# A change to a kernel

A Trainium2 kernel in Tile. Each change is traced through the code before it is run; then its result is given, and at the end why.

## The inputs

From the reference program:

~~~python
D_MODEL = 1024
BATCH = 1
SEQ = 512
DEPTH = 1
N_HEADS = 16
HEAD_DIM = 64
N_KV = 4
HPG = N_HEADS // N_KV
ATTN_DIM = N_HEADS * HEAD_DIM
KV_DIM = N_KV * HEAD_DIM
CMP_BLOCK = 32
CMP_STRIDE = 16
CMP_HIDDEN = 256
SEL_BLOCK = 64
N_SEL = 16
WINDOW = 512
Q_BLOCK = 128
FORCE_BONUS = 1e4
LRU_WIDTH = 1024
LRU_BLOCKS = 16
LRU_BW = LRU_WIDTH // LRU_BLOCKS
CONV_W = 4
LRU_C = 8.0
D_FF = -(-8 * D_MODEL // 768) * 256
IN_DIM = ATTN_DIM + 6 * KV_DIM + 3 * N_HEADS + 2 * LRU_WIDTH + 2 * D_MODEL
EPS = 1e-6
kernel_name = "hybrid_nsa_rglru_gated_block"
~~~

The reference program's inputs, by name, type and shape:

~~~text
x: float32 [1, 512, 1024]
norm1_g: float32 [1, 1024]
w_in: float32 [1, 1024, 6704]
q_norm_g: float32 [1, 64]
k_norm_g: float32 [1, 3, 64]
cmp_pos_k: float32 [1, 32, 64]
cmp_w1_k: float32 [1, 32, 64, 256]
cmp_b1_k: float32 [1, 256]
cmp_w2_k: float32 [1, 256, 64]
cmp_b2_k: float32 [1, 64]
cmp_pos_v: float32 [1, 32, 64]
cmp_w1_v: float32 [1, 32, 64, 256]
cmp_b1_v: float32 [1, 256]
cmp_w2_v: float32 [1, 256, 64]
cmp_b2_v: float32 [1, 64]
conv_w: float32 [1, 4, 1, 1024]
conv_b: float32 [1, 1024]
lru_wa: float32 [1, 16, 64, 64]
lru_ba: float32 [1, 1024]
lru_wi: float32 [1, 16, 64, 64]
lru_bi: float32 [1, 1024]
lru_lambda: float32 [1, 1024]
w_o_attn: float32 [1, 1024, 1024]
w_o_lru: float32 [1, 1024, 1024]
w_out: float32 [1, 1024, 1024]
norm2_g: float32 [1, 1024]
w_gate: float32 [1, 1024, 2816]
w_up: float32 [1, 1024, 2816]
w_down: float32 [1, 2816, 1024]
~~~

## The kernel

This version passes the check below. Parts that the changes do not touch are left out, as marked.

~~~python
import math
from contextlib import ExitStack
import concourse.bass as bass
import concourse.tile as tile
from concourse import mybir
from concourse._compat import with_exitstack
from concourse.masks import make_identity
F32 = mybir.dt.float32
F32R = mybir.dt.float32r
I32 = mybir.dt.int32
AF = mybir.ActivationFunctionType
OP = mybir.AluOpType
AX = mybir.AxisListType
PSUM = bass.MemoryType.PSUM
DRAM = bass.MemoryType.DRAM
P = 128
T = 512
D = 1024
NT = T // P
KT = D // P
NH = 16
NKV = 4
HD = 64
FF = 2816
FT = FF // P
NCMP = 31
BIG = 1e32
TAIL = 16.0
FILL_RATE = 2.55
EPS = 1e-6
C_LRUX = 2608
C_LRUG = 3632
C_MERGE = 4656
V_N1, V_N2, V_CW, V_CB, V_BA, V_BI, V_LAM, V_QG, V_KG, V_PK, V_PV = (
    0, 8, 16, 48, 56, 64, 72, 80, 81, 84, 100)
NVEC = 116
def cm(name, c0):
    return ("cols", name, ((c0, c0 + P),), 0, KT)
def cols(name, ranges, k0, nk):
    return ("cols", name, ranges, k0, nk)
K_COLS = ((1536, 1792), (2048, 2304))
V_COLS = ((1792, 2048),)
VG_COLS = ((2304, 2608),)
N_EARLY = 6
def w1_after(c):
    return [c] if c < 4 else [2 * c - 4, 2 * c - 3]
def weight_chunks():
    L = []
    L += [cm("w_in", C_LRUG), cm("w_in", C_LRUX), cm("w_in", C_LRUG + P)]
    L += [("diag", "lru_wa"), ("diag", "lru_wi"), cm("w_in", C_LRUX + P)]
    for c in range(2, 8):
        L += [cm("w_in", C_LRUG + P * c), cm("w_in", C_LRUX + P * c)]
    L += [("w2",)]
    L += [cm("w_in", 1024 + P * c) for c in range(4)]
    for c in range(N_EARLY):
        L += [cm("w_in", C_MERGE + P * c)]
        L += [("w1", "cmp_w1_" + "kv"[j // 4], j % 4) for j in w1_after(c)]
    L += [cols("w_in", K_COLS, 2 * c, 2) for c in range(4)]
    for h in range(2):
        L += [cols("w_in", ((512 * h, 512 * h + 512),), 2 * c, 2) for c in range(4)]
    L += [cols("w_in", V_COLS, 4 * c, 4) for c in range(2)]
    L += [cols("w_in", VG_COLS, 3 * c, min(3, 8 - 3 * c)) for c in range(3)]
# ... lines 63 to 69 stand in the diff
        L += [cols("w_down", ((512 * h, 512 * h + 512),), 2 * c, 2) for c in range(FT // 2)]
    return L
def chunk_cols(key):
    if key[0] == "cols":
        return key[4] * sum(b - a for a, b in key[2])
    return 256 if key[0] == "w2" else 1024
@with_exitstack
def hybrid_block_kernel(ctx: ExitStack, tc: tile.TileContext, x: bass.AP, wpk: bass.AP,
                        vecs: bass.AP, rows: bass.AP, out: bass.AP):
    nc = tc.nc
    act, dve, pool, pe = nc.scalar, nc.vector, nc.gpsimd, nc.tensor
    ctx.enter_context(tc.manual_schedule())
    def open_pool(**kw):
        es = ExitStack()
        return es.enter_context(tc.tile_pool(reuse_waits="tile", **kw)), es
    def f(ap):
        return ap.bitcast(F32)
    const, _ = open_pool(name="const", bufs=1)
    ctx.enter_context(_)
    dram = ctx.enter_context(tc.tile_pool(name="spill", bufs=1, space=DRAM))
# ... lines 90 to 110 stand in the diff
                self.loaded += 1
        def cut_steps(self, upto, on_hi=None, on_lo=None, n_steps=1):
            while self.cut_ <= min(upto, self.stop - 1):
                i = self.cut_
                self.load(i)
                n = chunk_cols(keys[i])
                pool_ = self.pools[i % len(self.pools)]
                if keys[i][0] == "w2":
                    hi, lo = [self.pools[1].tile([P, n], F32R, tag=m, name=m, bufs=1) for m in ("w2h", "w2l")]
                else:
                    hi = pool_.tile([P, 1024], F32R, tag="hi", name="whi")[:, :n]
                    lo = pool_.tile([P, 1024], F32R, tag="lo", name="wlo")[:, :n]
                raw = self.raw.pop(i)
                self.parts[i] = (hi, lo)
                self.cut_ += 1
                for c in range(n_steps):
                    sl = slice(c * n // n_steps, (c + 1) * n // n_steps)
                    (on_hi or act.copy)(hi[:, sl], raw[:, sl])
                    yield
                    eng = on_lo or self.los[i % len(self.los)]
                    eng.tensor_tensor(out=lo[:, sl], in0=raw[:, sl], in1=f(hi[:, sl]), op=OP.subtract)
                    yield
        def cut(self, upto, **kw):
            for _ in self.cut_steps(upto, **kw):
                pass
        def get(self, key, k, ahead=1):
            i = self.used
            assert keys[i] == key, (keys[i], key)
            self.used += 1
            self.cut(i + ahead)
            self.load(i + ahead + 2)
            hi, lo = self.parts.pop(i)
            return [w.rearrange("p (k c) -> p k c", k=k) for w in (hi, lo)]
    W = Weights()
    def split(hi, lo, src):
        act.copy(hi, src)
        dve.tensor_tensor(out=lo, in0=src, in1=f(hi), op=OP.subtract)
    def split_scaled(hi, lo, src, g):
        act.activation(hi, src, AF.Copy, scale=g)
        dve.scalar_tensor_tensor(lo, src, g, f(hi), op0=OP.mult, op1=OP.subtract)
    def mm3(acc, a, b, start, stop):
        ah, al = a
        bh, bl = b
        pe.matmul(acc, lhsT=ah, rhs=bh, start=start, stop=False)
        pe.matmul(acc, lhsT=ah, rhs=bl, start=False, stop=False)
        pe.matmul(acc, lhsT=al, rhs=bh, start=False, stop=stop)
    def rsqrt_col(y, ss, scale, pool_, v0=None, w0=-0.5 * EPS):
        w = pool_.tile([P, 1], F32, tag="rcw", name="rcw")
        a = pool_.tile([P, 1], F32, tag="rca", name="rca")
        act.activation(a, ss, AF.Sqrt, bias=eps if v0 is None else v0, scale=scale)
        dve.tensor_scalar(w, ss, -0.5 * scale, w0, op0=OP.mult, op1=OP.add)
        dve.reciprocal(y, a)
        dve.tensor_scalar(a, y, y, w, op0=OP.mult, op1=OP.mult)
        dve.tensor_scalar(y, a, 1.5, y, op0=OP.add, op1=OP.mult)
    def rsqrt(y, ss, scale, n, pool_):
        v = pool_.tile([P, n], F32, tag="rsv", name="rsv")
        a = pool_.tile([P, n], F32, tag="rsa", name="rsa")
        act.activation(a, ss, AF.Sqrt, bias=eps, scale=scale)
        dve.tensor_scalar(v, ss, scale, EPS, op0=OP.mult, op1=OP.add)
# ... lines 170 to 172 left out
        dve.scalar_tensor_tensor(y, a, 1.5, y, op0=OP.add, op1=OP.mult)
    def square_sum(src, dump, pool_):
        ss = pool_.tile([P, 1], F32, tag="nss", name="nss")
        act.activation(dump, src, AF.Square, accum_out=ss)
        return ss
    ps, ps_es = open_pool(name="ps", bufs=1, space=PSUM)
    PS = {"dense": 4, "s": 2, "t": 2}
    def bank(tag):
        return ps.tile([P, 512], F32, tag=tag, name="ps_" + tag, bufs=PS[tag])
    lru, lru_es = open_pool(name="lru", bufs=1)
    stage2, _ = open_pool(name="stage2", bufs=2, side="right")
    ctx.enter_context(_)
    stage, stage_es = open_pool(name="stage", bufs=3, side="right")
    five = (stage2, stage, stage, stage2, stage)
    W.stage(five, (stage2,), (dve,))
    xa, xa_es = open_pool(name="xa", bufs=2, side="right")
    xs = [xa.tile([P, D], F32, tag="x", name="xt", bufs=4) for _ in range(NT)]
# ... lines 190 to 196 left out
    W.load(0)
    load_x(2)
    W.load(1)
    load_x(3)
    ident = const.tile([P, P], F32, name="ident")
    make_identity(nc, ident)
# ... lines 203 to 211 left out
    hT = [(hpool.tile([P, T], F32R, tag="h", name="hth"), hpool.tile([P, T], F32R, tag="h", name="htl"))
          for _ in range(KT)]
    xn = lru.tile([P, NT, D], F32, tag="m", name="xn")
    def norm1_rows(t):
        y = xa.tile([P, 1], F32, tag="nsy", name="nsy")
        rsqrt_col(y, square_sum(xs[t], xn[:, t, :], xa), 1.0 / D, xa)
        dve.tensor_scalar(xn[:, t, :], xs[t], y, None, op0=OP.mult)
    def norm1_t(h):
        sl = slice(2 * h * P, 2 * h * P + 2 * P)
        for k in range(KT):
            pt = bank("t" if k % 2 else "s")[:, :2 * P]
            for j in range(2):
                pe.transpose(pt[:, j * P:(j + 1) * P], xn[:, 2 * h + j, k * P:(k + 1) * P], ident)
            split_scaled(hT[k][0][:, sl], hT[k][1][:, sl], pt, vec[:, V_N1 + k:V_N1 + k + 1])
    def mm_cm(acc, w, acts, sl=slice(0, T), between=None):
        wh, wl = w
        for k in range(KT):
            if between and k == KT // 2:
                between()
            mm3(acc[:, sl], (wh[:, k, :], wl[:, k, :]), [m[:, sl] for m in acts[k]], k == 0, k == KT - 1)
    def proj_cm(key, acts=None, tag="dense", **kw):
        w = W.get(key, KT, **kw)
        acc = bank(tag)
        mm_cm(acc, w, acts or hT)
        return acc
    lru_d = dram.tile([8, P, T], F32, name="lru_d")
    mg_d = dram.tile([16, P, T], F32, name="mg_d")
# ... lines 239 to 244 left out
    def lru_consts():
# ... lines 246 to 252 left out
        dve.tensor_scalar(s, e, 2.0, None, op0=OP.add)
# ... lines 254 to 258 left out
        for k in range(7, 0, -1):
            dve.scalar_tensor_tensor(pz, pz, 1.0 / (2 * k + 1), s2, op0=OP.add, op1=OP.mult)
        dve.scalar_tensor_tensor(pz, pz, 1.0, s, op0=OP.add, op1=OP.mult)
        dve.tensor_scalar(e, lam, -1.0, 0.0, op0=OP.mult, op1=OP.max)
        dve.scalar_tensor_tensor(pz, pz, 2.0, e, op0=OP.mult, op1=OP.add)
# ... lines 264 to 266 left out
    cd = const.tile([P, NT, 32], F32, name="cd")
    valid = const.tile([P, NT], F32, name="valid")
    live = {}
    def lru_conv(c, acc):
        xb, xc = lt(n=T + 3), lt()
        pool.memset(xb[:, 0:3], 0.0)
        act.copy(xb[:, 3:T + 3], acc)
        cw = [vec[:, V_CW + 8 * j + c:V_CW + 8 * j + c + 1] for j in range(4)]
        dve.tensor_scalar(xc, xb[:, 0:T], cw[0], vec[:, V_CB + c:V_CB + c + 1], op0=OP.mult, op1=OP.add)
        for j in range(1, 4):
            dve.scalar_tensor_tensor(xc, xb[:, j:j + T], cw[j], xc, op0=OP.mult, op1=OP.add)
        live[c] = xc
    def lru_parts(c):
        xch, xcl = lt(F32R), lt(F32R)
        split(xch, xcl, live[c])
        live[c] = (live[c], xch, xcl)
    def lru_gates(c):
        xc, xch, xcl = live[c]
        pr, pi = bank("s"), bank("s")
        mm3(pr, (wa[0][:, c, :], wa[1][:, c, :]), (xch, xcl), True, True)
        mm3(pi, (wi[0][:, c, :], wi[1][:, c, :]), (xch, xcl), True, True)
        live[c] = (xc, pr, pi)
    def lru_coeffs(c):
        xc, pr, pi = live.pop(c)
# ... lines 291 to 296 left out
        pool.tensor_scalar(nd, t_, 0.25, -0.25, op0=OP.mult, op1=OP.add)
        pool.tensor_scalar(e1, e1, math.exp(TAIL), 1.0, op0=OP.mult, op1=OP.add)
        dve.tensor_tensor(out=tv[:, c, :], in0=i, in1=xc, op=OP.mult)
        dve.tensor_tensor(out=nd, in0=e1, in1=nd, op=OP.mult)
        dve.scalar_tensor_tensor(nd, nd, 1.0, e1, op0=OP.add, op1=OP.mult)
        dve.scalar_tensor_tensor(av[:, c, :], t_, 1.0, nd, op0=OP.add, op1=OP.mult)
        dve.tensor_tensor(out=tv[:, c, :], in0=tv[:, c, :], in1=nd, op=OP.mult)
    def lru_scan(c):
        pool.tensor_tensor(out=tv[:, c, :], in0=tv[:, c, :], in1=mv[:, c, :], op=OP.mult)
        hs = live[c] = lt()
        dve.tensor_tensor_scan(hs, av[:, c, :], tv[:, c, :], 0.0, op0=OP.mult, op1=OP.add)
    def lru_out(c):
        lr = lt()
        pool.tensor_tensor(out=lr, in0=live.pop(c), in1=gg[:, c, :], op=OP.mult)
        nc.sync.dma_start(lru_d[c], lr)
    lo_half, hi_half = slice(0, 2 * P), slice(2 * P, T)
    acc3 = [bank("dense") for _ in range(3)]
    norm1_rows(0)
    norm1_rows(1)
    W.cut(0, on_lo=pool)
    norm1_t(0)
    first = [W.get(cm("w_in", C_LRUG), KT, ahead=0)]
    W.cut(1)
    norm1_rows(2)
    first.append(W.get(cm("w_in", C_LRUX), KT, ahead=0))
    norm1_rows(3)
    W.cut(2)
    consts = lru_consts()
    next(consts)
    first.append(W.get(cm("w_in", C_LRUG + P), KT, ahead=0))
    for a, w in zip(acc3, first):
        mm_cm(a, w, hT, lo_half)
    norm1_t(1)
    for a, w in zip(acc3, first):
        mm_cm(a, w, hT, hi_half)
    wa = W.get(("diag", "lru_wa"), 8, ahead=0)
    wi = W.get(("diag", "lru_wi"), 8, ahead=1)
    act.copy(gg[:, 0, :], acc3[0])
    lru_conv(0, acc3[1])
    accx = proj_cm(cm("w_in", C_LRUX + P), ahead=1)
    lru_parts(0)
    lru_gates(0)
    for _ in consts:
        pass
    act.copy(gg[:, 1, :], acc3[2])
    for c in range(2, 8):
        accg = proj_cm(cm("w_in", C_LRUG + P * c), ahead=1)
        lru_coeffs(c - 2)
        lru_conv(c - 1, accx)
        accx = proj_cm(cm("w_in", C_LRUX + P * c), ahead=1)
        lru_parts(c - 1)
        lru_gates(c - 1)
        act.copy(gg[:, c, :], accg)
        if c == 3:
            pool.iota(dm, pattern=[[-1, 512]], base=384, channel_multiplier=1,
                      allow_small_or_imprecise_dtypes=True)
            pool.iota(cd, pattern=[[P, NT], [-16, 32]], base=-31, channel_multiplier=1,
                      allow_small_or_imprecise_dtypes=True)
            pool.tensor_scalar(valid, cd[:, :, 0], 0.0, None, op0=OP.is_ge)
            for d in (dm, cd.rearrange("p t n -> p (t n)")):
                far = lt(n=d.shape[1])
                pool.tensor_scalar(far, d, 0.0, BIG, op0=OP.is_lt, op1=OP.mult)
                pool.tensor_tensor(out=d, in0=d, in1=far, op=OP.add)
    xa_es.close()
    bc, bc_es = open_pool(name="bc", bufs=2, side="right")
    bc2, bc2_es = open_pool(name="bc2", bufs=2, side="right")
# ... lines 363 to 365 left out
    def kv_evac(j, acc, copy):
        for gg2 in range(2):
            for par in range(2):
                o_ = kvp[par * 64:par * 64 + 64, j // 2, 2 * (j % 2) + gg2, :]
                i_ = acc[gg2 * 64:gg2 * 64 + 64, :].rearrange("p (u e) -> p u e", e=2)[:, :, par]
                copy(o_, i_)
    w2 = W.get(("w2",), 4, ahead=2)
    acck = [proj_cm(cm("w_in", 1024), ahead=2)]
# ... lines 374 to 376 left out
    acck.append(proj_cm(cm("w_in", 1024 + P), ahead=2))
    kv_evac(0, acck[0], act.copy)
    acck.append(proj_cm(cm("w_in", 1024 + 2 * P), ahead=2))
    lru_gates(7)
    lru_coeffs(7)
    kv_evac(1, acck[1], act.copy)
    def merge_gate(c, pool_, acc, **kw):
        mt = pool_.tile([P, T], F32, tag="mt", name="mt", **kw)
        act.activation(mt, acc, AF.Tanh, scale=0.5)
# ... lines 386 to 389 left out
    def blocks_add(kv, v):
        pos = vec[:, (V_PK, V_PV)[kv] + 8 * v:(V_PK, V_PV)[kv] + 8 * v + 8]
        pool.tensor_tensor(out=shifted[:, :, :, :NCMP],
                           in0=kvp[:, kv].rearrange("p g (n j) -> p j g n", j=8)[:, :, :, v:v + NCMP],
                           in1=pos[:, :, None, None].to_broadcast([P, 8, NKV, NCMP]), op=OP.add)
    def blocks_split(kv, v):
        blk[kv, v] = hi, lo = [bc2.tile([P, 8, P], F32R, tag="blk" + m, name="blk" + m) for m in "hl"]
        split(hi, lo, shifted.rearrange("p j g n -> p j (g n)"))
    def hidden_gelu(kv, hid):
        hx = hxt[:, 256 * kv:256 * kv + 256]
        hu = bc.tile([P, 256], F32, tag="hu", name="hu", bufs=1)
        dve.tensor_tensor(out=hx, in0=hid, in1=rowt[:, 256 * kv:256 * kv + 256], op=OP.add)
        dve.tensor_tensor(out=hu, in0=hx, in1=hx, op=OP.mult)
        dve.tensor_scalar(hu, hu, 0.044715, 1.0, op0=OP.mult, op1=OP.add)
        dve.tensor_tensor(out=hu, in0=hu, in1=hx, op=OP.mult)
        act.activation(hu, hu, AF.Tanh, scale=0.7978845608028654)
        dve.scalar_tensor_tensor(hx, hu, 1.0, hx, op0=OP.add, op1=OP.mult)
        return hx
    def hidden_t(hx):
        pt = bank("t")[:, :256]
        for j in range(2):
            pe.transpose(pt[:, j * P:(j + 1) * P], hx[:, j * P:(j + 1) * P], ident)
        hh = bc.tile([P, 256], F32R, tag="hh", name="hh", bufs=1)
        hl = bc.tile([P, 256], F32R, tag="hl", name="hl", bufs=1)
        split_scaled(hh, hl, pt, 0.5)
        return hh, hl
    def second_layer(kv, hp):
        pc = bank("t")[:, :HD]
        for j in range(2):
            mm3(pc, [m[:, j * P:(j + 1) * P] for m in hp], [m[:, 2 * kv + j, :] for m in w2], j == 0, j == 1)
        kc = bc.tile([P, HD], F32, tag="kc", name="kc")
        dve.tensor_tensor(out=kc, in0=pc, in1=rowt[:, 512 + HD * kv:512 + HD * (kv + 1)], op=OP.add)
        return kc
    def cmp_keys(kc):
        sq = bc.tile([P, HD], F32, tag="kcs", name="kcs", bufs=1)
        y = bc.tile([P, 1], F32, tag="nsy", name="nsy")
        rsqrt_col(y, square_sum(kc, sq, bc), 1.0 / HD, bc)
# ... lines 427 to 430 left out
    def cmp_keys_t(kc2):
        pt = bank("t")[:, :P]
        pe.transpose(pt, kc2, ident)
        spots = [m[:, 96:].rearrange("p (g n) -> p g n", n=P)[:, :, :32] for m in kpad]
        split_scaled(*spots, pt.rearrange("p (g n) -> p g n", n=32),
                     vec[:, V_KG:V_KG + 1])
    def cmp_values(kc):
        vc = bc.tile([P, P], F32R, tag="vc", name="vc", bufs=1)
        split(vc[:, :HD], vc[:, HD:], kc)
# ... lines 440 to 448 left out
    acck.append(proj_cm(cm("w_in", 1024 + 3 * P), ahead=2))
# ... lines 450 to 454 left out
    acc = None
    for c in range(N_EARLY):
        prev, acc = acc, proj_cm(cm("w_in", C_MERGE + P * c), ahead=2)
# ... lines 458 to 506 left out
    def square_rows(src):
        ss = bt.tile([P, NT, 8], F32, tag="hss", name="hss")
        for t in range(NT):
            sq = bc.tile([P, 512], F32, tag="hx", name="sq", bufs=1)
# ... lines 511 to 520 left out
    def pair_transpose(src, c):
        pt = bank("t")
# ... lines 523 to 526 left out
    def key_stacks(kn, c):
        br, gp2 = divmod(c, 2)
        gain = vec[:, V_KG + 1 + br:V_KG + 2 + br]
        pt = pair_transpose(kn, c)
        rows_ = [(slice(r0, r0 + HD), slice(HD - r0, P - r0)) for r0 in (0, HD)]
        stacks = [[kpool.tile([P, T], F32R, tag="k", name="k" + m) for m in "hl"] for _ in rows_]
        for (_, kl), (_, other) in zip(stacks, rows_):
            pool.memset(f(kl[other]), 0.0)
        for (kh, _), (r, _) in zip(stacks, rows_):
            act.activation(kh[r], pt[r], AF.Copy, scale=gain[r])
        for (kh, kl), (r, _) in zip(stacks, rows_):
# ... lines 538 to 541 left out
    def query_stacks(qn, c, h0):
        pt = pair_transpose(qn, c)
        todo = []
        for p0 in (0, HD):
            h = h0 + 2 * c + p0 // HD
            r0 = HD * (h // 4 % 2)
            src, r, other = slice(p0, p0 + HD), slice(r0, r0 + HD), slice(HD - r0, P - r0)
# ... lines 549 to 551 left out
        for q, src, r, other in todo:
            dve.scalar_tensor_tensor(q[other], pt[src], qg[src], f(q[r]), op0=OP.mult, op1=OP.subtract)
    def value_stacks(br, t, acc):
        src = acc[:, :256].rearrange("p (g d) -> p g d", d=HD)
# ... lines 556 to 561 left out
        for _ in range(NT):
# ... lines 563 to 565 left out
        for c, key in enumerate(tm_keys(ranges, step)):
# ... lines 567 to 575 left out
    W.stop = keys.index(cm("w_in", C_MERGE + P * N_EARLY))
# ... lines 577 to 587 left out
    def between_q(src, stacks):
        def between(c):
            (square_rows, scale_rows, lambda _: stacks(0, 2), lambda _: None)[c](src)
        return between
# ... lines 592 to 597 left out
    def hold(dst, accs):
        for t, acc in enumerate(accs):
            act.copy(dst[:, t, :], acc)
# ... lines 601 to 603 left out
    qn1 = bt.tile([P, NT, 512], F32, tag="big", name="kqn")
# ... lines 605 to 607 left out
    W.stage(five, (stage2,), (dve,))
    def between_vg(c):
        if c == 0:
            scale_rows(qn1)
        if c == 2:
            assert W.cut_ == W.used, (W.cut_, W.used)
            W.stop = len(keys)
            W.stage((stage2,), (stage2,), (dve,))
            W.cut(W.used)
            W.load(W.used + 2)
# ... lines 618 to 620 left out
    for t, acc in enumerate(accs):
        value_stacks(0, t, acc)
    accs = proj_tm(VG_COLS, 3, 304, between_vg)
    for t, acc in enumerate(accs):
# ... lines 625 to 628 left out
    dve.tensor_scalar(gates, gates, 0.5, 0.5, op0=OP.mult, op1=OP.add)
    dve.tensor_tensor(out=gcmp, in0=gates[:, :, 0:48:3], in1=valid[:, :, None].to_broadcast([P, NT, NH]),
                      op=OP.mult)
    bt_es.close()
    bc_es.close()
    stage_es.close()
    ps_es.close()
    at, at_es = open_pool(name="attn", bufs=2, side="right")
    ps, ps_es = open_pool(name="ps_attn", bufs=1, space=PSUM)
    PS.clear()
    PS.update(dense=2, s=2, t=2, pv=2)
# ... lines 640 to 645 left out
    def cmp_scores(g):
        acc = bank("s")
# ... lines 648 to 652 left out
    def cmp_scores_copy(g):
        acc = cstate[g]
        sT = at.tile([P, T], F32, tag="sT", name="sT", bufs=1)
        act.copy(sT, acc)
        cstate[g] = sT
    def cmp_scores_t(g):
        sT = cstate[g]
        pt = bank("t")
        for t in range(NT):
            pe.transpose(pt[:, t * P:(t + 1) * P], sT[:, t * P:(t + 1) * P], ident)
        cstate[g] = pt
    def cmp_bias(g):
        pt = cstate[g].rearrange("p (t i n) -> p t i n", i=4, n=32)
        sc = at.tile([P, 16, 32], F32, tag="sT", name="sc", bufs=1)
        st = at.tile([P, 3, 16], F32, tag="cst", name="cst")
        sq = sc.rearrange("p (t i) n -> p t i n", i=4)
        for i in range(4):
            dve.scalar_tensor_tensor(sq[:, :, i, :], cd, -slopes[4 * g + i], pt[:, :, i, :],
                                     op0=OP.mult, op1=OP.add)
# ... lines 672 to 675 left out
    def cmp_sub(g):
        sc, st = cstate[g]
        pool.tensor_tensor(out=sc, in0=sc, in1=st[:, 0, :, None].to_broadcast([P, 16, 32]), op=OP.subtract)
    def cmp_exp(g):
        sc, _ = cstate[g]
        act.activation(sc, sc, AF.Exp)
    def cmp_sum(g):
        sc, st = cstate[g]
        dve.tensor_reduce(st[:, 1, :], sc, AX.X, OP.add)
# ... lines 685 to 694 left out
    def cmp_probs_t(g):
        sc, _ = cstate.pop(g)
        pt = bank("t")
        for t in range(NT):
            pe.transpose(pt[:, t * P:(t + 1) * P],
                         sc[:, 4 * t:4 * t + 4, :].rearrange("p i n -> p (i n)"), ident)
        cstate[g] = pt
    def cmp_probs_hi(g):
        pt = cstate[g]
        pch = at.tile([P, T], F32R, tag="pch", name="pch", bufs=2)
        act.copy(pch, pt)
        cstate[g] = (pt, pch)
    def cmp_probs_lo(g):
        pt, pch = cstate.pop(g)
        pcl = at.tile([P, T], F32R, tag="pcl", name="pcl", bufs=2)
        dve.tensor_tensor(out=pcl, in0=pt, in1=f(pch), op=OP.subtract)
        pcx[g] = (pch, pcl)
    def scores(h, br, t):
# ... lines 713 to 715 left out
        acc = accs[h, br, t] = bank("s")[:, :n]
        lq = qst[h][:, t * P:(t + 1) * P]
        pe.matmul(acc, lhsT=lq, rhs=kh[:, :n], start=True, stop=False)
        pe.matmul(acc, lhsT=lq, rhs=kl[:, :n], start=False, stop=True)
    def row_max(h, br, t):
        if br == 0 and t == 0:
            stat[h] = at.tile([P, 2, 2, NT], F32, tag="st", name="st", bufs=3)
        p = probs[h, br, t] = at.tile([P, P * (t + 1)], F32, tag=f"p{t}", name=f"p{t}", bufs=3 + t // 2)
        dve.tensor_tensor_reduce(out=p, in0=accs.pop((h, br, t)), in1=bias[h][:, 384 - t * P:512], scale=-1.0,
                                 scalar=3e38, op0=OP.add, op1=OP.min, accum_out=stat[h][:, 0, br, t:t + 1])
    def exponent(h, br, t):
        p = probs[h, br, t]
        act.activation(p, p, AF.Exp, bias=stat[h][:, 0, br, t:t + 1], scale=-1.0,
                       accum_out=stat[h][:, 1, br, t:t + 1])
    def normalize(h, br):
# ... lines 731 to 734 left out
        for t in range(NT):
# ... lines 736 to 738 left out
    def probs_t(h, gi):
        pt = bank("t")
        o_ = 0
        for br, k in GROUPS[gi]:
            for t in range(k, NT):
                pe.transpose(pt[:, o_:o_ + P], probs[h, br, t][:, k * P:(k + 1) * P], ident)
                o_ += P
        pts[h, gi] = [pt]
    def probs_hi(h, gi):
        ph = at.tile([P, T], F32R, tag="pth", name="pth", bufs=3)
        act.copy(ph, pts[h, gi][0])
        pts[h, gi].append(ph)
    def probs_lo(h, gi):
        pt, ph = pts[h, gi]
        pl = at.tile([P, T], F32R, tag="ptl", name="ptl", bufs=3)
        dve.tensor_tensor(out=pl, in0=pt, in1=f(ph), op=OP.subtract)
        pts[h, gi] = (ph, pl)
    def values_cmp(h):
        pvs[h] = bank("pv")
# ... lines 758 to 760 left out
    def values(h, gi):
        ph, pl = pts.pop((h, gi))
        o_ = 0
        for si, (br, k) in enumerate(GROUPS[gi]):
            w = T - k * P
            lv = vst[:, br, k, h // 4, :]
            pe.matmul(pvs[h][:, k * P:], lhsT=lv, rhs=ph[:, o_:o_ + w], start=False, stop=False)
            pe.matmul(pvs[h][:, k * P:], lhsT=lv, rhs=pl[:, o_:o_ + w], start=False,
                      stop=gi == 4 and si == 1)
            o_ += w
    def combine_a(h):
        if h % 2 == 0:
            cstate["o"] = at.tile([P, T], F32, tag="ot", name="ot", bufs=1)
        r = slice(HD * (h % 2), HD * (h % 2) + HD)
        act.copy(cstate["o"][r], pvs[h][HD:])
    def combine_b(h):
        ot = cstate["o"]
        r = slice(HD * (h % 2), HD * (h % 2) + HD)
        dve.tensor_tensor(out=ot[r], in0=pvs.pop(h)[:HD], in1=ot[r], op=OP.add)
        if h % 2:
# ... lines 781 to 783 left out
            pool.tensor_tensor(out=al, in0=ot, in1=f(ah), op=OP.subtract)
# ... lines 785 to 794 left out
    def do_later():
        while later:
            later.pop(0)()
# ... lines 798 to 802 left out
    def lru_split(k):
        pool_, tag = (kpool, "k") if k < 3 else (hpool, "h")
        hi = pool_.tile([P, T], F32R, tag=tag, name="lh")
        lo = pool_.tile([P, T], F32R, tag=tag, name="ll")
        raw = lraw.pop(k)
        act.copy(hi, raw)
        lT.append((hi, lo))
        def rest():
            dve.tensor_tensor(out=lo, in0=raw, in1=f(hi), op=OP.subtract)
            if k + 2 < KT:
                lru_load(k + 2)
        later.append(rest)
    def fill_tile(key, acts, on_k=None):
        w = W.get(key, KT, ahead=0)
        box["cuts"] = W.cut_steps(W.used, n_steps=4)
        acc = bank("dense")
        for k in range(KT):
# ... lines 820 to 823 left out
            for _ in mm3_steps(acc, (w[0][:, k, :], w[1][:, k, :]), acts[k], k == 0, k == KT - 1):
                yield
        for _ in box["cuts"]:
            pass
        return acc
    def filler():
        for c in range(N_EARLY, 16):
            def on_k(k):
                if c == 15 and k in (2, 3):
                    lru_load(k - 2)
                elif c == 15 and k == 4:
                    box["lru"] = 3
            acc = yield from fill_tile(cm("w_in", C_MERGE + P * c), hT, on_k)
            later.append(lambda c=c, acc=acc: merge_gate(c, at, acc, bufs=1))
        box["lru"] = KT
        for c in range(8):
# ... lines 840 to 842 left out
            acc = yield from fill_tile(cm("w_o_lru", P * c), lT, on_k)
            pool_, tag = (hpool, "h") if c < 6 else (kpool, "k")
            u = pool_.tile([P, T], F32, tag=tag, name="u")
            later.append(lambda u=u, m=box["m"], acc=acc: dve.scalar_tensor_tensor(u, m, 1.0, acc, op0=OP.add, op1=OP.mult))
            ml.append(u)
    def mm3_steps(acc, a, b, start, stop):
        for i, (l, r) in enumerate(((0, 0), (0, 1), (1, 0))):
# ... lines 850 to 854 left out
    def fill_up(n):
        nonlocal owed
# ... lines 857 to 864 left out
    order = [(h, br, t) for h in range(NH) for br in range(2) for t in range(NT)]
# ... lines 866 to 874 left out
    for n in range(8 * NH + 9):
# ... lines 876 to 888 left out
        new = T_AT.get(j) if 0 <= h < NH else None
        if new is not None:
            probs_t(h, new)
            lag = (h, new)
        g, cj = divmod(n - 16, 32)
        if 0 <= g < 3 and cj in CMP_AT:
            CMP_AT[cj](g + 1)
        if H < NH:
            exponent(*order[n])
            if j == 3 and H + 1 < NH:
                head_bias(H + 1)
        if new is not None:
            probs_hi(*lag)
        next(box["cuts"], None)
        if j == 1 and H > 1:
            combine_a(H - 2)
        do_later()
        fill_up(FILL_RATE)
        if new is not None:
            pend.append((n + (3 if new == 0 else 2), h, new))
        while pend and pend[0][0] <= n:
            _, h_, g_ = pend.pop(0)
            if g_ == 0:
                values_cmp(h_)
            values(h_, g_)
    combine_a(NH - 1)
    combine_b(NH - 1)
    for _ in fill:
        do_later()
    do_later()
    mT = []
    for c in range(8):
        mt = gate_tile(c, tag="lr")
        acc = proj_cm(cm("w_o_attn", P * c), [aT[k] for k in range(8)], tag="s", ahead=1)
        dve.scalar_tensor_tensor(mt, mt, 1.0, acc, op0=OP.add, op1=OP.mult)
        dve.tensor_tensor(out=mt, in0=mt, in1=ml[c], op=OP.add)
        hi = hpool.tile([P, T], F32R, tag="h", name="mh")
        lo = hpool.tile([P, T], F32R, tag="h", name="ml")
        split_scaled(hi, lo, mt, 0.5)
        mT.append((hi, lo))
    at_es.close()
    q_es.close()
    k_es.close()
    v_es.close()
# ... lines 933 to 1064 stand in the diff
            m = np.concatenate([m[:, i:j] for i, j in ranges], axis=1)
            parts.append(m.reshape(nk, P, -1).transpose(1, 0, 2))
        elif key[0] == "diag":
            m = np.zeros((P, 8, P), np.float32)
            for b in range(16):
                r = HD * (b % 2)
                m[r:r + HD, b // 2, r:r + HD] = w[key[1]][b]
            parts.append(m)
        elif key[0] == "w1":
            m = w[key[1]].reshape(16, P, 256)[4 * key[2]:4 * key[2] + 4]
            parts.append(m.transpose(1, 0, 2))
        else:
            m = np.stack([w["cmp_w2_" + s].reshape(2, P, HD) for s in "kv"])
            parts.append(m.transpose(2, 0, 1, 3))
    wpk = np.concatenate([np.ascontiguousarray(p).reshape(-1) for p in parts])
    def col(v):
        return v.reshape(-1, P).T
    dup = lambda v: np.concatenate([v, v]).reshape(P, 1)
    pos = lambda v: v.reshape(16, P).T
    vecs = np.concatenate(
        [col(w["norm1_g"]), col(w["norm2_g"])]
        + [col(w["conv_w"][j, 0]) for j in range(4)]
        + [col(w[n]) for n in ("conv_b", "lru_ba", "lru_bi", "lru_lambda")]
        + [dup(w["q_norm_g"])] + [dup(w["k_norm_g"][j]) for j in range(3)]
        + [pos(w["cmp_pos_k"]), pos(w["cmp_pos_v"])], axis=1)
    rows = np.concatenate([w[n] for n in ("cmp_b1_k", "cmp_b1_v", "cmp_b2_k", "cmp_b2_v", "norm2_g")])
    rows = np.broadcast_to(rows, (P, rows.size))
    return {"x": np.ascontiguousarray(a["x"].reshape(T, D)), "wpk": wpk,
            "vecs": np.ascontiguousarray(vecs), "rows": np.ascontiguousarray(rows)}
def kernel(**inputs):
    import concourse.bacc as _bacc
    import concourse.tile as _tile
    from concourse.bass_utils import run_bass_kernel_spmd as _run
    nc = _bacc.Bacc("TRN2", target_bir_lowering=False, num_devices=1)
    arrays, args = {}, []
    for name, a in _pack(inputs).items():
        arrays[f"in_{name}_dram"] = a
        args.append(nc.dram_tensor(f"in_{name}_dram", a.shape, mybir.dt.from_np(a.dtype),
                                   kind="ExternalInput").ap())
    args.append(nc.dram_tensor("out_0_dram", (T, D), F32, kind="ExternalOutput").ap())
    with _tile.TileContext(nc) as tc:
        hybrid_block_kernel(tc, *args)
    r = _run(nc, [arrays], core_ids=[0])
    return r.results[0]["out_0_dram"].reshape(1, T, D)
~~~

## The check

Each version is built for the chip and then run in the instruction-level simulator with its race detector on. The run must end, and the outputs must be finite and agree with the reference within bounds. A version can fail by a data race, a semaphore race, a deadlock, NaN or inf, wrong values, a read of memory that it has not written, or a refusal by the build. The simulator fills memory that was never written with NaN and refuses most reads of bytes that still belong to an earlier tile. Tile gives a tile its slot at its first write; tiles of one tag take their slots in the order in which the code first writes them, while other ready work may be reordered; a deadlock over slots is found when the kernel is built.

## Change 1, to the kernel above

~~~diff
--- before.py
+++ after.py
@@ -63,7 +63,7 @@
     L += [cm("w_in", C_MERGE + P * c) for c in range(N_EARLY, 16)]
     L += [cm("w_o_lru", P * c) for c in range(8)]
     L += [cm("w_o_attn", P * c) for c in range(8)]
-    L += [cols("w_out", ((0, D),), k, 1) for k in range(KT)]
+    L += [cols("w_out", ((0, D),), k, 1) for k in range(KT)] * 2
     for f in range(FT):
         L += [cm("w_gate", P * f), cm("w_up", P * f)]
     for h in range(2):
@@ -90,21 +90,23 @@
     hpool, _ = open_pool(name="hpool", bufs=16)
     ctx.enter_context(_)
     keys = weight_chunks()
-    offs, o = [], 0
-    for key in keys:
-        offs.append(o)
+    at_key, o = {}, 0
+    for key in dict.fromkeys(keys):
+        at_key[key] = o
         o += P * chunk_cols(key)
+    offs = [at_key[key] for key in keys]
     class Weights:
         def __init__(self):
             self.loaded, self.cut_, self.used, self.stop = 0, 0, 0, len(keys)
-            self.raw, self.parts = {}, {}
+            self.raw, self.parts, self.raw_bufs = {}, {}, {}
         def stage(self, pools, raws, los):
             self.pools, self.raws, self.los = pools, raws, los
         def load(self, upto):
             while self.loaded <= min(upto, len(keys) - 1):
                 i = self.loaded
                 n = chunk_cols(keys[i])
-                raw = self.raws[i % len(self.raws)].tile([P, 1024], F32, tag="raw", name="raw", bufs=2)
+                pool_ = self.raws[i % len(self.raws)]
+                raw = pool_.tile([P, 1024], F32, tag="raw", name="raw", bufs=self.raw_bufs.get(id(pool_), 2))
                 nc.sync.dma_start(raw[:, :n], bass.AP(tensor=wpk.tensor, offset=wpk.offset + offs[i],
                                                       ap=[[n, P], [1, n]]))
                 self.raw[i] = raw[:, :n]
@@ -933,132 +935,311 @@
     ps_es.close()
     def late_pool(**kw):
         p_, es = open_pool(**kw)
-        ctx.enter_context(es)
-        return p_
-    stage3 = late_pool(name="stage3", bufs=3, side="right")
-    x2p = late_pool(name="x2p", bufs=1)
-    h2p = late_pool(name="h2p", bufs=1)
-    gp = late_pool(name="gp", bufs=28)
-    fp = late_pool(name="fp", bufs=2, side="right")
-    ps = late_pool(name="ps_ffn", bufs=8, space=PSUM)
-    PS.clear()
-    PS.update(b=8)
-    W.stage((stage2, stage3, stage3, stage2, stage3), (stage2, stage3), (dve,))
-    x2 = x2p.tile([P, NT, D], F32, name="x2")
-    for t in range(NT):
-        nc.sync.dma_start(x2[:, t, :], x[t * P:(t + 1) * P, :])
-    def wkey(name, h, c):
-        return cols(name, ((512 * h, 512 * h + 512),), 2 * c, 2)
-    h2q = [[h2p.tile([P, 4, T], F32R, name=f"h2{m}{b}") for m in "hl"] for b in range(2)]
-    h2T = [[m[:, k % 4, :] for m in h2q[k // 4]] for k in range(KT)]
-    xn2, sums = {}, {}
+        return p_, es
+    stage3, _ = late_pool(name="stage3", bufs=3, side="right")
+    ctx.enter_context(_)
+    ga, _ = late_pool(name="ga", bufs=6)
+    ctx.enter_context(_)
+    fp, _ = late_pool(name="fp", bufs=10)
+    ctx.enter_context(_)
+    h2p, h2_es = late_pool(name="h2p", bufs=1)
+    sp, sp_es = late_pool(name="sums", bufs=3)
+    ps, _ = late_pool(name="ps_ffn", bufs=1, space=PSUM)
+    ctx.enter_context(_)
+    ring = (stage2, stage3, stage3, stage2, stage3)
+    W.stage(ring, ring, (dve,))
+    W.raw_bufs = {id(stage2): 2, id(stage3): 3}
+    x2_d = dram.tile([NT, P, D], F32, name="x2_d")
+    def at_bank(i):
+        return ps.tile([P, 512], F32, tag=f"b{i}", name="ps_b", bufs=1)
+    def half(name="t"):
+        return fp.tile([P, 512], F32, tag="t", name=name)
     halves = (slice(0, 512), slice(512, D))
-    gain2 = [gp.tile([P, 512], F32, tag="g", name="gain2") for _ in halves]
+    gain2 = [ga.tile([P, 512], F32, tag="g", name="gain2") for _ in halves]
     for sl, g in zip(halves, gain2):
         nc.sync.dma_start(g, rows[:, 640 + sl.start:640 + sl.stop])
+    x2, xn2, sums, acc = {}, {}, {}, {}
+    def x2_load(t):
+        x2[t] = [half("x2") for _ in halves]
+        for sl, v in zip(halves, x2[t]):
+            nc.sync.dma_start(v, x[t * P:(t + 1) * P, sl])
     def norm2_sums(t):
-        xn2[t] = [gp.tile([P, 512], F32, tag="g", name="xn2") for _ in halves]
+        xn2[t] = [half("xn2") for _ in halves]
         ss, v0, w0 = [fp.tile([P, 2], F32, tag="n" + m, name="n" + m, bufs=2) for m in "svw"]
         for h, sl in enumerate(halves):
-            dve.tensor_tensor(out=x2[:, t, sl], in0=x2[:, t, sl], in1=acc[t][h], op=OP.add)
-            act.activation(fp.tile([P, T], F32, tag="sg", name="sq"), x2[:, t, sl], AF.Square,
-                           accum_out=ss[:, h:h + 1])
-            pool.tensor_tensor(out=xn2[t][h], in0=x2[:, t, sl], in1=gain2[h], op=OP.mult)
+            v = x2[t][h]
+            dve.tensor_tensor(out=v, in0=v, in1=acc[t][h], op=OP.add)
+            nc.sync.dma_start(x2_d[t, :, sl], v)
+            act.activation(acc[t][h], v, AF.Square, accum_out=ss[:, h:h + 1])
+            pool.tensor_tensor(out=xn2[t][h], in0=v, in1=gain2[h], op=OP.mult)
         dve.tensor_scalar(v0[:, :1], ss[:, :1], 1.0 / D, EPS, op0=OP.mult, op1=OP.add)
         dve.tensor_scalar(w0[:, :1], v0[:, :1], -0.5, None, op0=OP.mult)
         sums[t] = (ss[:, 1:], v0[:, :1], w0[:, :1])
     def norm2_scale(t):
         ss, v0, w0 = sums[t]
-        y = fp.tile([P, 1], F32, tag="nsy", name="nsy")
+        y = fp.tile([P, 1], F32, tag="nsy", name="nsy", bufs=2)
         rsqrt_col(y, ss, 1.0 / D, fp, v0, w0)
         act.activation(xn2[t][0], xn2[t][0], AF.Copy, scale=y)
         dve.tensor_scalar(xn2[t][1], xn2[t][1], y, None, op0=OP.mult)
+    NB = ("B11", "B21", "B22", "T1", "T2", "T3", "T4")
+    h2 = {n: [h2p.tile([P, 4, 2 * P], F32R, name=f"h2{m}{n}") for m in "hl"] for n in NB}
+    b11, d0 = {}, {}
+    def block(n, t, src):
+        sl = slice((t % 2) * P, (t % 2) * P + P)
+        split(*[m[:, :, sl] for m in h2[n]], src.rearrange("p (k n) -> p k n", n=P))
     def norm2_t(t):
+        pt = [at_bank(2 * t + b) for b in range(2)]
         for b in range(2):
-            pt = bank("b")
             for kk in range(4):
-                pe.transpose(pt[:, kk * P:(kk + 1) * P], xn2[t][b][:, kk * P:(kk + 1) * P], ident)
-            split(*[m[:, :, t * P:(t + 1) * P] for m in h2q[b]], pt.rearrange("p (k n) -> p k n", n=P))
-    acc = [[bank("b") for _ in range(2)] for _ in range(NT)]
+                pe.transpose(pt[b][:, kk * P:(kk + 1) * P], xn2[t][b][:, kk * P:(kk + 1) * P], ident)
+        return pt
+    def blocks_early(t, pt):
+        block("B11", t, pt[0])
+        block("B21", t, pt[1])
+        b11[t] = ga.tile([P, 512], F32, tag="g", name="b11")
+        d0[t] = ga.tile([P, 512], F32, tag="g", name="d0")
+        act.copy(b11[t], pt[0])
+        dve.tensor_tensor(out=d0[t], in0=pt[1], in1=b11[t], op=OP.subtract)
+    def blocks_late(t, pt):
+        t1, t2, t3, t4 = [half(f"t{i}") for i in range(4)]
+        act.copy(t1, pt[0])
+        dve.tensor_tensor(out=t3, in0=pt[1], in1=t1, op=OP.subtract)
+        pool.tensor_tensor(out=t2, in0=t3, in1=b11[t - 2], op=OP.add)
+        pool.tensor_tensor(out=t1, in0=t1, in1=b11[t - 2], op=OP.subtract)
+        pool.tensor_tensor(out=t4, in0=d0[t - 2], in1=t3, op=OP.subtract)
+        block("B22", t, pt[1])
+        block("T3", t, t3)
+        return (("T2", t2), ("T1", t1), ("T4", t4))
+    A_OF = {1: "A11", 2: "A12", 3: "S4", 4: "A22", 5: "S1", 6: "S2", 7: "S3"}
+    B_OF = {1: "B11", 2: "B21", 3: "B22", 4: "T4", 5: "T1", 6: "T2", 7: "T3"}
+    NO = FT // 2
+    seq = [(o, p) for o in range(NO) for p in (1, 2, 6, 5, 7, 4, 3)]
+    first_key = keys.index(cm("w_gate", 0))
+    S, parts, raws, banks, c2s = {}, {}, {}, {}, {}
+    made = 0
+    def raw_of(o, f, n):
+        i = first_key + 4 * o + 2 * f + n
+        if i not in raws:
+            raws[i] = W.raw.pop(i)
+        return raws[i]
+    def load_upto(o, n):
+        W.load(min(first_key + 4 * o + n, first_key + 2 * FT - 1))
+    def a_of(o, name, n):
+        if name[0] == "S":
+            return S[o, name][:, 512 * n:512 * n + 512]
+        return raw_of(o, int(name[1]) - 1, n)[:, 512 * (int(name[2]) - 1):512 * int(name[2])]
+    SUMS = {"S1": ("A21", OP.add, "A22"), "S2": ("S1", OP.subtract, "A11"),
+            "S3": ("A11", OP.subtract, "A21"), "S4": ("A12", OP.subtract, "S2")}
+    def add_up(o, name):
+        S[o, name] = sp.tile([P, 1024], F32, tag="S", name="S")
+        a, op, b = SUMS[name]
+        for n in range(2):
+            pool.tensor_tensor(out=a_of(o, name, n), in0=a_of(o, a, n), in1=a_of(o, b, n), op=op)
+    def adds(s):
+        if s < len(seq):
+            o, p = seq[s]
+            for name in {6: ("S1", "S2"), 7: ("S3",)}.get(p, ()):
+                add_up(o, name)
+    def prep(s):
+        nonlocal made
+        if s >= len(seq):
+            return
+        o, p = seq[s]
+        pool_ = ring[made % 5]
+        made += 1
+        hi = pool_.tile([P, 1024], F32R, tag="hi", name="whi")
+        lo = pool_.tile([P, 1024], F32R, tag="lo", name="wlo")
+        parts[s] = (hi, lo)
+        if A_OF[p][0] == "S":
+            src = S.pop((o, A_OF[p])) if p != 6 else S[o, "S2"]
+            split(hi, lo, src)
+            if p == 5:
+                add_up(o, "S4")
+                load_upto(o, 6)
+            return
+        for n in range(2):
+            sl = slice(512 * n, 512 * n + 512)
+            split(hi[:, sl], lo[:, sl], a_of(o, A_OF[p], n))
+        if p == 4:
+            load_upto(o, 8)
+    def product(s):
+        o, p = seq[s]
+        banks[o, p] = b = at_bank(s % 8)
+        hi, lo = parts.pop(s)
+        bh, bl = h2[B_OF[p]]
+        for n in range(2):
+            for k in range(4):
+                sl = slice(512 * n + k * P, 512 * n + k * P + P)
+                mm3(b[:, 256 * n:256 * n + 256], (hi[:, sl], lo[:, sl]), (bh[:, k, :], bl[:, k, :]), k == 0, k == 3)
+    graw = {}
+    def g_tile(i):
+        if i not in graw:
+            pool_, tag = (hpool, "h") if i < 16 else (ga, "g")
+            graw[i] = pool_.tile([P, T], F32, tag=tag, name="g")
+        return graw[i]
+    def both(a):
+        return a.rearrange("p (n t) -> p n t", n=2)
+    def gated(i, c):
+        sg = half("sg")
+        act.activation(sg, c[:, 0, :], AF.Silu)
+        pool.tensor_tensor(out=g_tile(i), in0=sg, in1=c[:, 1, :], op=OP.mult)
+    held = {}
+    def post(s):
+        o, p = seq[s]
+        def add(out, q, u):
+            dve.tensor_tensor(out=out, in0=both(banks[o, q]), in1=both(held[u]), op=OP.add)
+        def corner(i, j):
+            return c2s[o, i][:, :, 256 * j:256 * j + 256]
+        if p == 1:
+            held[1] = half("u1")
+            act.copy(held[1], banks[o, 1])
+            for i in range(2):
+                c2s[o, i] = fp.tile([P, 2, 512], F32, tag=f"c{i}", name="c", bufs=1)
+        elif p == 2:
+            add(corner(0, 0), 2, 1)
+        elif p == 6:
+            held[2] = half("u2")
+            add(both(held[2]), 6, 1)
+        elif p == 7:
+            held[3] = half("u3")
+            held[4] = half("u4")
+            add(both(held[3]), 7, 2)
+            add(both(held[4]), 5, 2)
+            add(corner(1, 1), 5, 3)
+        elif p == 4:
+            add(corner(1, 0), 4, 3)
+            gated(2 * o + 1, c2s.pop((o, 1)))
+        elif p == 3:
+            add(corner(0, 1), 3, 4)
+            gated(2 * o, c2s.pop((o, 0)))
+    def w_out(ahead):
+        k = w_out.n % KT
+        w_out.n += 1
+        return k, W.get(cols("w_out", ((0, D),), k, 1), 1, ahead=ahead)
+    w_out.n = 0
     def out_mm(t, k, w):
         for h in range(2):
             mm3(acc[t][h], [m[:, t * P:(t + 1) * P] for m in mT[k]],
                 [m[:, 0, 512 * h:512 * h + 512] for m in w], k == 0, k == KT - 1)
+    for t in range(NT):
+        acc[t] = [at_bank(2 * t + h) for h in range(2)]
+    x2_load(0)
+    x2_load(1)
+    for _ in range(KT):
+        k, w = w_out(2)
+        for t in (0, 1):
+            out_mm(t, k, w)
     late = 3
-    for k in range(KT - late):
-        w = W.get(cols("w_out", ((0, D),), k, 1), 1, ahead=2)
-        for t in range(NT):
+    for i in range(KT - late):
+        k, w = w_out(2)
+        if i == 0:
+            norm2_sums(0)
+        elif i == 1:
+            norm2_scale(0)
+            norm2_sums(1)
+            x2_load(2)
+        elif i == 2:
+            blocks_early(0, norm2_t(0))
+            norm2_scale(1)
+            x2_load(3)
+        elif i == 4:
+            blocks_early(1, norm2_t(1))
+        for t in (2, 3):
             out_mm(t, k, w)
-    ws = [W.get(cols("w_out", ((0, D),), k, 1), 1, ahead=late - 1 - i) for i, k in enumerate(range(KT - late, KT))]
-    W.cut(W.used + 1)
-    for t in range(NT):
-        for k in range(late):
-            if t == 3 and k == late - 1:
-                norm2_t(1)
-            out_mm(t, KT - late + k, ws[k])
-        if t == 3:
-            W.cut(W.used + 2, on_lo=pool)
-        if t:
-            norm2_scale(t - 1)
-        norm2_sums(t)
-        if t == 2:
-            norm2_t(0)
+    ws = [w_out(late - 1 - i) for i in range(late)]
+    W.cut_ = W.used
+    W.load(W.used + 3)
+    prep(0)
+    prep(1)
+    for k, w in ws:
+        out_mm(2, k, w)
+    adds(2)
+    norm2_sums(2)
+    for k, w in ws:
+        out_mm(3, k, w)
+    norm2_scale(2)
+    pt = norm2_t(2)
+    norm2_sums(3)
+    late2 = blocks_late(2, pt)
     norm2_scale(3)
-    gT = []
-    units = [(n, i) for i in range(FT) for n in ("w_gate", "w_up")]
-    early = 3
-    w, acc = [], []
-    for n, i in units[:early]:
-        w.append(W.get(cm(n, P * i), KT, ahead=0))
-        acc.append(bank("b"))
-        mm_cm(acc[-1], w[-1], h2T, lo_half, between=(lambda: norm2_t(len(w))) if len(w) > 1 else None)
-    gate_acc = None
-    for n, (name, i) in enumerate(units):
-        if n < early:
-            a = acc[n]
-            mm_cm(a, w[n], h2T, hi_half)
+    product(0)
+    post(0)
+    for n, src in late2:
+        block(n, 2, src)
+    pt = norm2_t(3)
+    product(1)
+    late3 = blocks_late(3, pt)
+    for n, src in late3:
+        block(n, 3, src)
+    AHEAD = 3
+    for s in range(2, 2 + AHEAD):
+        adds(s + 1)
+        prep(s)
+    gT = {}
+    def down_parts(i):
+        if i < 2:
+            hi, lo = [fp.tile([P, T], F32R, tag="t", name="g" + m) for m in "hl"]
+        else:
+            pool_, tag = (gb, "gb") if i < 16 else (hpool, "h")
+            hi, lo = [pool_.tile([P, T], F32R, tag=tag, name="g" + m) for m in "hl"]
+        split(hi, lo, graw.pop(i))
+        gT[i] = (hi, lo)
+    for s in range(2, len(seq)):
+        product(s)
+        adds(s + AHEAD + 1)
+        prep(s + AHEAD)
+        post(s - 1)
+        left = len(seq) - 1 - s
+        if left == 3:
+            W.used = W.cut_ = W.loaded
+            W.load(W.used + 1)
+        elif left == 2:
             W.cut(W.used)
-        else:
-            a = bank("b")
-            mm_cm(a, W.get(cm(name, P * i), KT, ahead=2), h2T)
-        if name == "w_gate":
-            gate_acc = a
-            continue
-        sg = fp.tile([P, T], F32, tag="sg", name="sg")
-        act.activation(sg, gate_acc, AF.Silu)
-        dve.tensor_tensor(out=sg, in0=sg, in1=a, op=OP.mult)
-        pool_, tag = (gp, "g") if i < 14 else (hpool, "h")
-        hi = pool_.tile([P, T], F32R, tag=tag, name="gh")
-        lo = pool_.tile([P, T], F32R, tag=tag, name="gl")
-        split(hi, lo, sg)
-        gT.append((hi, lo))
+        elif left == 1:
+            down_parts(0)
+        elif left == 0:
+            W.cut(W.used + 1)
+            down_parts(1)
+    post(len(seq) - 1)
+    sp_es.close()
+    h2_es.close()
+    gb, _ = late_pool(name="gb", bufs=28)
+    ctx.enter_context(_)
+    def wkey(name, h, c):
+        return cols(name, ((512 * h, 512 * h + 512),), 2 * c, 2)
     for h in range(2):
         tiles = [(t, 0, 512) for t in range(NT)]
         if h:
             tiles[-1:] = [(NT - 1, 0, 256), (NT - 1, 256, 512)]
-        acc = [bank("b") for _ in tiles]
+        acc = [at_bank(i) for i in ((5, 6, 7, 0), (1, 2, 3, 4, 5))[h]]
         for c in range(FT // 2):
             wh, wl = W.get(wkey("w_down", h, c), 2, ahead=2)
+            if h == 0:
+                for i in range(2 * c + 2, min(2 * c + 4, FT)):
+                    down_parts(i)
             last = c == FT // 2 - 1
             order = [(kk, i) for i in range(len(tiles)) for kk in range(2)] if last else \
                     [(kk, i) for kk in range(2) for i in range(len(tiles))]
+            if c == FT // 2 - 3:
+                xr = [half("xr") for _ in range(NT)]
+                for t in range(NT):
+                    nc.sync.dma_start(xr[t], x2_d[t, :, 512 * h:512 * h + 512])
             for kk, i in order:
                 k = 2 * c + kk
                 t, n0, n1 = tiles[i]
                 mm3(acc[i][:, :n1 - n0], [m[:, t * P:(t + 1) * P] for m in gT[k]],
                     (wh[:, kk, n0:n1], wl[:, kk, n0:n1]), k == 0, k == FT - 1)
         for (t, n0, n1), a in zip(tiles, acc):
-            if n0 == 0:
-                o_ = fp.tile([P, 512], F32, tag="o", name="o", bufs=3)
+            o_ = xr[t][:, n0:n1]
             n = 512 * h
-            dve.tensor_tensor(out=o_[:, n0:n1], in0=x2[:, t, n + n0:n + n1], in1=a[:, :n1 - n0], op=OP.add)
-            nc.sync.dma_start(out[t * P:(t + 1) * P, n + n0:n + n1], o_[:, n0:n1])
+            dve.tensor_tensor(out=o_, in0=o_, in1=a[:, :n1 - n0], op=OP.add)
+            nc.sync.dma_start(out[t * P:(t + 1) * P, n + n0:n + n1], o_)
 def _pack(inputs):
     import numpy as np
     a = {k: np.asarray(v) for k, v in inputs.items()}
     w = {k: a[k][0] for k in a if k != "x"}
     parts = []
-    for key in weight_chunks():
+    for key in dict.fromkeys(weight_chunks()):
         if key[0] == "cols":
             _, name, ranges, k0, nk = key
             m = w[name][k0 * P:(k0 + nk) * P]
~~~

### Trace

1. The hunks, in order.
- `weight_chunks`: the 8 `w_out` keys appear twice.
- `Weights`: `offs` by key through `dict.fromkeys`; `raw_bufs` sets the raw slots per pool.
- Tail pools: `ga` (6), `fp` (10), `h2p`, `sp` (3), then `gb` (28); PSUM tags `b0`..`b7`, one buffer each.
- `x2` halves are spilled to the DRAM tile `x2_d`; `w_out` runs over tokens 0-1, then 2-3.
- Gate/up become 7 block products per pair of f blocks, with `prep`, `adds`, `product`, `post`.
- Down projection: `down_parts`, `xr` reloads, banks by index.
- `_pack`: each distinct key is packed once.

2. Keys and offsets. Are all keys hashable and is the packing the same? `cm` and `cols` give tuples of tuples, `K_COLS` included. `at_key` and `_pack` both walk `dict.fromkeys(weight_chunks())`, so offsets agree. `w_out.n % KT` gives 0..7 twice, which meets the assert in `get`.

3. Indices. 6+12+1+4 = 23; the early loop adds 6 merge and 8 w1 keys, 37; K 4, Q 8, V 2, VG 3 make 54; 10+8+8 make 80. `w_out` is 80..95, `first_key` is 96, gate/up 96..139, `w_down` from 140. At left==3, `W.loaded` is 140 because `load_upto` is capped at `first_key + 2 * FT - 1` = 139, and p=4 of o=10 was prepared at s=72. `get(wkey("w_down",0,0))` then matches.

4. Algebra. With A = W^T, `a_of` takes f from `name[1]` and the d half from `name[2]`. `blocks_late` gives t3=B22-B12, t2=t3+B11, t1=B12-B11, t4=(B21-B11)-t3=B21-T2. The S sums are A21+A22, S1-A11, A11-A21, A12-S2. `post`: C11=P1+P2; u2=P1+P6; u3=u2+P7; u4=u2+P5; C22=u3+P5; C21=u3+P4, the plus sign matching T4=B21-T2; C12=u4+P3. This is the seven-product identity. In `t1` the in-place subtraction comes after t3 has read it. `t-2` pairs the same 128 columns as `t % 2`.

5. PSUM groups. In `product` the n=1 group starts in a bank that already holds the n=0 columns. The Trainium skill says `first_mm` clears bits over the bank but not data; the n=0 group has ended and its columns are not written again, so its sum stands.

6. Bank reuse. `acc[t]` sits in banks 2t, 2t+1; its last access is the Square written into it by ACT, a legal fp32 PSUM write, in `norm2_sums(t)`, issued before `norm2_t(t)` takes the tag again. Products use s%8: s=4 takes bank 4 after `blocks_late(2)`, s=6 takes bank 6 after `blocks_late(3)`. P5's bank is read in the post of p=7, one product later, far before s+8. The last products 69..76 use 5,6,7,0,1,2,3,4; down h=0 takes 5,6,7,0, all posted. `both(banks)` is the only PSUM input of each DVE add, and GpSimd works only on SBUF tiles.

7. Tag "t" with 10 slots. x2 0 and 1 take 4, xn2 0 and 1 take 4, x2 2 takes 2: ten. `x2_load(3)` waits for x2 0, whose readers and store were issued earlier on their queues. `blocks_late(2)` needs 4 while x2[3] and xn2[3] hold 4 and the older ones are finished. Later u1..u4 and sg fit. At the end gT 0 and 1 hold 4, xr 4; the second xr set takes 2 free slots and returned ones. Slots come from the free pool, so the long-lived four do no harm.

8. Raw slots, five. At o=0 raws 96..99 are held. The load in prep of p=5 comes after S3 (adds run one position ahead) and after S4, so both f=0 raws are finished when `load_upto(o, 6)` asks for three. p=4 finishes the f=1 pair, then two more load. Index i+5 returns to the pool of i, so 2+3 slots suffice. `adds` for the next o (position 9) runs at s=5, after the load at s=2.

9. S slots, three. S1, S2, S3 are live; S1 is split before S4 is written; S2 and S3 are finished before the next S1. No shortage.

10. hi/lo slots at the switch. The three `ws` chunks are 93, 94, 95: residues 3, 4, 0, so stage2, stage3, stage2. `prep(0)` takes `ring[0]`, stage2, whose two slots are both held by `ws`, and those are read only later in `out_mm(2)` and `out_mm(3)`. Does this lock? ACT and then DVE stop at prep(0) until the PE has passed `out_mm(3, k, w)`. The PE needs the parts of 93..95, cut inside the `w_out` calls before prep(0), plus mT and `acc[2]`, `acc[3]`, already open in banks 4..7. Nothing it needs is behind prep(0) on ACT or DVE: `norm2_sums(2)` and `norm2_t(2)` feed only later PE work. So the wait is long but not circular. A scheduler that halted all engines at the blocked write would lock; the stated rule lets other ready work go on.

11. Steady hi/lo. At `prep(s+3)` only s+1 and s+2 are still unread: three of five. At left==2 `W.cut(140)` lands in stage2, where 73 has been used and 75 is live: one slot free.

12. hpool and ga. mT holds 16 "h" slots until `out_mm(3)`; g 0..15 follow. g 16..21 take the six ga slots after gain2, b11 and d0. `down_parts` 2..15 fill 28 gb slots; 16..21 take 12 "h" slots after g 0..15 are split. `gb` is assigned before any call with i ≥ 2.

13. Space, bytes: hpool 32768, stage2 24576 (w2 went to `pools[1]`, the closed `stage`), stage3 36864, ga 12288, fp 28672 plus about 900, h2p 57344, sp 12288: about 205700 of about 212800. About 7100 remain for `const`, whose printed tiles are small (ident 512, cd 512, valid 16); others stand in omitted lines. It fits on what is printed.

14. Spill. `x2_d` is a tile, written by `norm2_sums` and read by the xr DMAs, so Tile orders them through the completion semaphore. The output adds use matching `n0:n1` slices and cover all columns.

15. Weighing. No certain fault was found. The riskiest new access is prep(0)'s write into a stage2 slot that `ws` still holds; `for k, w in ws: out_mm(3, k, w)` frees it without needing ACT. Next comes tight space. The forecast is a pass, with a slot deadlock as the main alternative.

Verdict before the run: it passes the check (chance of passing: 73 in 100).

### Result

The version passed the check. It also gave the right result on a Trainium2 chip.

## Why change 1 passed

A near version deadlocked:

~~~text
DeadlockException: Deadlock detected!
Tile raw_6993 (needed by I-6994, InstDMACopy from kernel.py::110) is waiting for a slot of tag 'raw' (without tag= or offset=, a tile's tag is its name) of pool 'stage2' (bufs=2); all of that tag's slots are held by raw_6746, raw_6851.
If the tiles on a line above must be live at the same time, raise bufs= for their tag or give some of them another tag.
  line 1286, in kernel: with _tile.TileContext(nc) as tc:
~~~

From that version to this one (the hunks that bear on the fault; one other is left out):

~~~diff
--- before.py
+++ after.py
@@ -1014,8 +1014,5 @@
     B_OF = {1: "B11", 2: "B21", 3: "B22", 4: "T4", 5: "T1", 6: "T2", 7: "T3"}
     NO = FT // 2
-    seq = [(0, 1), (0, 2)]
-    for o in range(NO):
-        seq += [(o, 6), (o, 5), (o, 7)]
-        seq += [(o + 1, 1), (o, 4), (o + 1, 2), (o, 3)] if o + 1 < NO else [(o, 4), (o, 3)]
+    seq = [(o, p) for o in range(NO) for p in (1, 2, 6, 5, 7, 4, 3)]
     first_key = keys.index(cm("w_gate", 0))
     S, parts, raws, banks, c2s = {}, {}, {}, {}, {}
@@ -1024,7 +1021,8 @@
         i = first_key + 4 * o + 2 * f + n
         if i not in raws:
-            W.load(i)
             raws[i] = W.raw.pop(i)
         return raws[i]
+    def load_upto(o, n):
+        W.load(min(first_key + 4 * o + n, first_key + 2 * FT - 1))
     def a_of(o, name, n):
         if name[0] == "S":
@@ -1041,5 +1039,5 @@
         if s < len(seq):
             o, p = seq[s]
-            for name in {6: ("S1", "S2"), 7: ("S3",), 3: ("S4",)}.get(p, ()):
+            for name in {6: ("S1", "S2"), 7: ("S3",)}.get(p, ()):
                 add_up(o, name)
     def prep(s):
@@ -1055,26 +1053,23 @@
         if A_OF[p][0] == "S":
             src = S.pop((o, A_OF[p])) if p != 6 else S[o, "S2"]
-            act.copy(hi, src)
-            dve.tensor_tensor(out=lo, in0=src, in1=f(hi), op=OP.subtract)
+            split(hi, lo, src)
+            if p == 5:
+                add_up(o, "S4")
+                load_upto(o, 6)
             return
         for n in range(2):
             sl = slice(512 * n, 512 * n + 512)
             split(hi[:, sl], lo[:, sl], a_of(o, A_OF[p], n))
-    BANKS = ({1: 0, 2: 1, 5: 2}, {1: 3, 2: 6, 5: 7})
+        if p == 4:
+            load_upto(o, 8)
     def product(s):
         o, p = seq[s]
-        onto = {6: 1, 7: 1, 4: 1, 3: 5}.get(p)
-        if not onto:
-            banks[o, p] = at_bank(BANKS[o % 2][p])
-        b = banks[o, onto or p]
+        banks[o, p] = b = at_bank(s % 8)
         hi, lo = parts.pop(s)
         bh, bl = h2[B_OF[p]]
         for n in range(2):
-            dst = b[:, 256 * n:256 * n + 256]
             for k in range(4):
                 sl = slice(512 * n + k * P, 512 * n + k * P + P)
-                for i, (l, r) in enumerate(((hi, bh), (hi, bl), (lo, bh))):
-                    pe.matmul(dst, lhsT=l[:, sl], rhs=r[:, k, :],
-                              start=not onto and n == 0 and k == 0 and i == 0, stop=k == 3 and i == 2)
+                mm3(b[:, 256 * n:256 * n + 256], (hi[:, sl], lo[:, sl]), (bh[:, k, :], bl[:, k, :]), k == 0, k == 3)
     graw = {}
     def g_tile(i):
@@ -1083,34 +1078,39 @@
             graw[i] = pool_.tile([P, T], F32, tag=tag, name="g")
         return graw[i]
-    def gated(i, gate, up, sl, eng):
-        sg = half("sg")[:, :sl.stop - sl.start]
-        act.activation(sg, gate, AF.Silu)
-        eng.tensor_tensor(out=g_tile(i)[:, sl], in0=sg, in1=up, op=OP.mult)
-    held = {}
-    LO, HI = slice(0, 256), slice(256, 512)
-    def hold_sum(o, p):
-        held[o, p] = half("held")
-        act.copy(held[o, p], banks[o, 1])
     def both(a):
         return a.rearrange("p (n t) -> p n t", n=2)
+    def gated(i, c):
+        sg = half("sg")
+        act.activation(sg, c[:, 0, :], AF.Silu)
+        pool.tensor_tensor(out=g_tile(i), in0=sg, in1=c[:, 1, :], op=OP.mult)
+    held = {}
     def post(s):
         o, p = seq[s]
-        if p in (1, 6):
-            hold_sum(o, p)
+        def add(out, q, u):
+            dve.tensor_tensor(out=out, in0=both(banks[o, q]), in1=both(held[u]), op=OP.add)
+        def corner(i, j):
+            return c2s[o, i][:, :, 256 * j:256 * j + 256]
+        if p == 1:
+            held[1] = half("u1")
+            act.copy(held[1], banks[o, 1])
+            for i in range(2):
+                c2s[o, i] = fp.tile([P, 2, 512], F32, tag=f"c{i}", name="c", bufs=1)
         elif p == 2:
-            c2s[o] = fp.tile([P, 2, 512], F32, tag="c", name="c", bufs=2)
-            dve.tensor_tensor(out=c2s[o][:, :, LO], in0=both(banks.pop((o, 2))), in1=both(held.pop((o, 1))), op=OP.add)
+            add(corner(0, 0), 2, 1)
+        elif p == 6:
+            held[2] = half("u2")
+            add(both(held[2]), 6, 1)
         elif p == 7:
-            hold_sum(o, 7)
-            c = held.pop((o, 7))
-            dve.tensor_tensor(out=c, in0=banks[o, 5], in1=c, op=OP.add)
-            gated(2 * o + 1, c[:, LO], c[:, HI], HI, pool)
+            held[3] = half("u3")
+            held[4] = half("u4")
+            add(both(held[3]), 7, 2)
+            add(both(held[4]), 5, 2)
+            add(corner(1, 1), 5, 3)
         elif p == 4:
-            b = banks.pop((o, 1))
-            gated(2 * o + 1, b[:, LO], b[:, HI], LO, dve)
+            add(corner(1, 0), 4, 3)
+            gated(2 * o + 1, c2s.pop((o, 1)))
         elif p == 3:
-            c = c2s.pop(o)
-            dve.tensor_tensor(out=c[:, :, HI], in0=both(banks.pop((o, 5))), in1=both(held.pop((o, 6))), op=OP.add)
-            gated(2 * o, c[:, 0, :], c[:, 1, :], slice(0, 512), pool)
+            add(corner(0, 1), 3, 4)
+            gated(2 * o, c2s.pop((o, 0)))
     def w_out(ahead):
         k = w_out.n % KT
~~~

The place that the message names is the raw ring: `raw_bufs` gives 2+3 slots and each `o` needs four chunks, so a load is safe when it waits only on work already written. The passing `prep` ensures it: at p=5, `add_up(o, "S4")` is written before `load_upto(o, 6)`, and `adds`, which runs one position ahead, wrote S3 just before it in the same pass, so both f=0 chunks have had their last read. At p=4 the last f=1 read precedes `load_upto(o, 8)`.

The near version loaded inside `raw_of` and left S4 to `adds` at p=3, after it had prepared `(o+1, 1)`. By count, likely at s=9: `prep(12)`, that is (2,1), loads chunk 105 into stage2, whose slots hold 100 and 103. Chunk 100 is freed only by S4 of o=1, in `adds(15)` at s=11. On Pool that stands behind `gated` from post of (0,3), which needs a Silu that ACT reaches only after splitting 105: a cycle. At o=0 S4 had no such Pool work before it, which likely explains why the first turn got through.

The message gives the rule, both stage2 slots held. It does not name the chunks or the Pool and ACT link; those are read from the code. No program was built for the near version.

The trace in hindsight. The forecast was right. Step 8 decided it: S3 and S4 come before `load_upto(o, 6)`. It did not look at the Pool and ACT order that made the near version cyclic.

Step 8: "asks for three" holds only at o=0 (100, 101, 102); at o=1 it is two, 105 and 106, because 104 is already loaded. Step 6: p=7 is one product after p=5, as it says, but the read of P5 (position 3) in `post(4)` is written after `product(5)`, two products after P5; bank reuse at s+8 still holds.

The build and run settle step 10's hi/lo wait and step 13's space, which rested on left-out `const` lines. Step 15 called prep(0)'s slot the riskiest; the near run points to the raw slots instead.

To carry over. When a change reorders uses of a small ring of loaded chunks, check at each load that the last read of the chunk it replaces is written earlier, and that the engine doing that read does not first wait on an engine stalled by the load.
